# A change to a kernel

A Trainium2 kernel in raw Bass. Each change is traced through the code before it is run; then its result is given, and at the end why.

## The inputs

From the reference program:

~~~python
D_MODEL = 2048
BATCH = 1
SEQ = 256
DEPTH = 1
N_MIXERS = 3
D_FF = 4 * D_MODEL
D_PLE = 256
NORM_EPS = 1e-6
LN_EPS = 1e-5
NEG = -1e30
NSA_HEADS = 16
NSA_KV_HEADS = 4
NSA_HPG = NSA_HEADS // NSA_KV_HEADS
NSA_HEAD_DIM = D_MODEL // NSA_HEADS
NSA_CMP_LEN = 32
NSA_CMP_STRIDE = 16
NSA_CMP_HIDDEN = NSA_HEAD_DIM
NSA_SEL_LEN = 64
NSA_SEL_TOPK = 16
NSA_SEL_LOCAL = 2
NSA_WINDOW = 512
NSA_Q_BLOCK = 32
NSA_FORCE = 1e9
NSA_IN_WIDTH = NSA_HEADS * NSA_HEAD_DIM + 6 * NSA_KV_HEADS * NSA_HEAD_DIM + 3 * NSA_HEADS
CONV_WIDTH = 31
CONV_INNER = D_MODEL
GLA_HEADS = 4
GLA_DK = D_MODEL // 2 // GLA_HEADS
GLA_DV = D_MODEL // GLA_HEADS
GLA_GATE_RANK = 16
GLA_GATE_NORM = 16.0
GLA_CHUNK = 64
GLA_IN_WIDTH = 2 * GLA_HEADS * GLA_DK + 2 * GLA_HEADS * GLA_DV + GLA_GATE_RANK
MIX_WIDTH = D_MODEL
BLOCK = 128
EPS = 1e-6
SWA_HEADS = 16
SWA_KV_HEADS = 2
SWA_HEAD_DIM = 64
SWA_GROUP = SWA_HEADS // SWA_KV_HEADS
WINDOW = 128
REL_BUCKETS = 32
REL_MAX_DIST = 128
MLA_HEADS = 8
def setup_inputs(seed=0):
    out = dict(first_inputs(seed))
    for name, value in second_inputs(seed + 1).items():
        if name != "x":
            out[name + "_2"] = value
    return out
def setup_inputs(seed=0):
    import zlib
    import numpy as np
    out = dict(_drawn_inputs(seed))
    spreads = {}
    factors = {'norm_mix': 8.0,
     'norm_ffn': 3.435,
     'norm_ple': 200.0,
     'norm_final': 2.675,
     'nsa_cmp_pos_k': 8.0,
     'nsa_cmp_pos_v': 8.0,
     'b_mod_2': 3.643,
     'attn_norm_g_2': 8.0,
     'swa_sinks_2': 26.67,
     'rel_bias_2': 3.228,
     'mla_q_norm_g_2': 8.0,
     'mla_kv_norm_g_2': 8.0,
     'mlp_norm_g_2': 6.149,
     'final_norm_g_2': 21.9}
    for name, (base, spread) in spreads.items():
        noise = np.random.default_rng([zlib.crc32(name.encode()), seed]).standard_normal(out[name].shape)
        drawn = base * np.exp(spread * noise) if base else spread * noise
        out[name] = __import__('jax').numpy.asarray(drawn.astype(out[name].dtype))
    for name, factor in factors.items():
        out[name] = (out[name] * factor).astype(out[name].dtype)
    return out
~~~

## The kernel

This version passes the check below. Parts that the changes do not touch are left out, as marked.

~~~python
from contextlib import ExitStack, contextmanager
import concourse.bass as bass
from concourse import mybir
import numpy as np
F32 = mybir.dt.float32
F32R = mybir.dt.float32r
BF16 = mybir.dt.bfloat16
ALU = mybir.AluOpType
ACT = mybir.ActivationFunctionType
AX = mybir.AxisListType
P = 128
S = 256
D = 2048
T = S // P
KC = D // P
# ... lines 16 to 22 left out
NSA_HEADS, NSA_G, DH = 16, 4, 128
HPG = NSA_HEADS // NSA_G
CMP_LEN, CMP_STRIDE = 32, 16
N_CMP = (S - CMP_LEN) // CMP_STRIDE + 1
CPAD = 32
# ... lines 28 to 30 left out
GT = 3 * P
SLOTS = 4
# ... lines 33 to 38 left out
    def at(self, sem, ahead=0):
        v = self.n.get(sem, 0) + ahead
        return self.reg * self.per[sem] + v if self.reg is not None and self.per.get(sem) else v
    def next(self, sem, k=1):
# ... lines 43 to 46 left out
    before = dict(counts.n)
# ... lines 48 to 55 left out
def program(nc, a):
    with ExitStack() as ctx:
        base = (nc.sbuf_base + 63) // 64 * 64
        cursor = [base]
        def place(name, shape, dt=F32, at=None):
            size = int(np.prod(shape[1:])) * (2 if dt == BF16 else 4)
            where = cursor[0] if at is None else at
            if at is None:
                cursor[0] += (size + 31) // 32 * 32
            assert where + size <= nc.sbuf_usable_end, (name, where + size)
            return nc.alloc_sbuf_tensor_at(name, shape, dt, offset=where)
# ... lines 67 to 74 left out
        xs = place("xs", [P, KC, 2, S], F32R)
# ... lines 76 to 79 left out
        kcmp = place("kcmp", [P, NSA_G, CPAD], at=work + 4096)
        cstat = place("cstat", [P, 3, T * NSA_HEADS], at=work + 4608)
        hid = place("hid", [P, NSA_G, 7 * CPAD], at=work)
        gsum = place("gsum", [3 * NSA_HEADS, 2, S], at=work + 5120)
        csig = place("csig", [P, NSA_G, N_CMP], at=work + 3584)
        M = area(24576)
        G = area(16384)
        U = area(43008)
        modraw = place("modraw", [P, 2, D], at=M)
        modacc = place("modacc", [P, D], at=M + 16384)
        prob = place("prob", [P, 2, 12 * P], at=M)
        probT = place("probT", [P, 2, 12 * P], at=M + 12288)
        blk = place("blk", [P, CMP_LEN, NSA_G, N_CMP], at=G)
# ... lines 93 to 98 stand in the diff
        vtok = place("vtok", [P, 2, T, NW], at=U + 32768)
        xn = place("xn", [P, T, D], at=U)
        vrow = place("vrow", [P, 3, P], at=U + 32768)
        gainrow = place("gainrow", [P, D], at=U + 16384)
        embed = place("embed", [P, T, D], at=U + 24576)
# ... lines 104 to 111 left out
        tok = place("tok", [P, T, 832], at=G)
        cqs = place("cqs", [P, 3, 2, S], F32R, at=G + 6656)
        ckvs = place("ckvs", [P, 1, 2, S], F32R, at=G + 12800)
# ... lines 115 to 119 left out
        gain1 = place("gain1", [P, D], at=G)
        gain2 = place("gain2", [P, D], at=G + 8192)
        toes = place("toes", [P, SWA_HEADS // 4, 4, S], at=xs_at + KC // 2 * 2 * S * 4)
        ident = place("ident", [P, P])
# ... lines 124 to 130 left out
        gates = place("gates", [P, T, 3 * NSA_HEADS])
        cmask = place("cmask", [P, 2, T, N_CMP])
# ... lines 133 to 140 left out
        COL = dict(mix=0, ffn=16, ple=32, attn=48, mlp=64, c=80, q=96, kv=99, b=P, k=P + 96, v=2 * P)
        onehot = place("onehot", [BUCKETS, P], at=U + 40960)
        relb = place("relb", [BUCKETS, SWA_HEADS], at=U + 41472)
        table = place("table", [SWA_HEADS, GT], at=G + 12288)
        tmp = place("tmp", [P, 2, S], at=work)
        ps = ctx.enter_context(nc.psum_tensor("ps", [P, 8, 512], F32))
        modrow = place("modrow", [6 * KC, P], at=work + 4096)
        rows_scratch = nc.dram_tensor("modulation_rows", [6 * KC, P], F32).ap()
        scratch = nc.dram_tensor("bias_by_distance", [SWA_HEADS, GT], F32).ap()
        def sem(name):
            return ctx.enter_context(nc.semaphore(name))
# ... lines 152 to 161 left out
        bias_placed, bias_sum, bias_table, bias_stored = sem("bias_placed"), sem("bias_sum"), sem("bias_table"), sem("bias_stored")
# ... lines 163 to 165 left out
        scaled_a, scaled_v, turned, x_upper, x_ready = sem("scaled_a"), sem("scaled_v"), sem("turned"), sem("x_upper"), sem("x_ready")
        mod_cols = sem("mod_cols")
        gain_landed, p_landed, p_turned, p_upper, p_ready = sem("gain_landed"), sem("p_landed"), sem("p_turned"), sem("p_upper"), sem("p_ready")
        pv_done = sem("pv_done")
        ple_gate = sem("ple_gate")
        mod_turned, mod_rows, mod_rows_stored, gain_row = sem("mod_turned"), sem("mod_rows"), sem("mod_rows_stored"), sem("gain_row")
# ... lines 172 to 177 stand in the diff
        toe_landed = [sem(f"toe_landed{i}") for i in range(4)]
        sink_gap = sem("sink_gap")
        lat_squares, lat_rms, lat_scaled, lat_turned, lat_upper, lat_ready = sem("lat_squares"), sem("lat_rms"), sem("lat_scaled"), sem("lat_turned"), sem("lat_upper"), sem("lat_ready")
        v_stored = sem("v_stored")
        pads_ready, krope_ready, kv_done, queries_copied = sem("pads_ready"), sem("krope_ready"), sem("kv_done"), sem("queries_copied")
        roped, heads_turned, heads_copied = sem("roped"), sem("heads_turned"), sem("heads_copied")
# ... lines 184 to 194 left out
        NSA_Q = NSA_HEADS * DH
# ... lines 196 to 205 left out
        def gate_view(t, g, branch):
            return gates[:, t, :].rearrange("p (h b) -> p h b", b=3)[:, HPG * g:HPG * g + HPG, branch]
        NSA_JOBS = [("nsa", g, b) for g in range(NSA_G) for b in range(2)]
# ... lines 209 to 213 left out
        def _(sp):
# ... lines 215 to 221 left out
            def unit(src, K, N, frees=(lower_ready, 2)):
# ... lines 223 to 226 left out
                dst = raw[:, slot, 0:K * N].rearrange("p (k n) -> p k n", n=N)
                sp.dma_start(dst, src).then_inc(landed[slot], 16)
# ... lines 229 to 238 left out
            def group(w, col, row=0, n=NW, mods=None):
                for j in range(4):
                    k = row + 4 * j
                    rows = bass.ds(k, 4) if not isinstance(row, int) else slice(k, k + 4)
                    cols = bass.ds(col, n) if not isinstance(col, int) else slice(col, col + n)
                    unit(w[:, rows, cols], 4, n)
                    if mods and j >= 2:
                        mod_unit(*mods[j - 2])
# ... lines 247 to 312 left out
        def _(pool):
# ... lines 314 to 334 left out
            nc.gpsimd.tensor_copy(ident_b[:], ident[:]).then_inc(consts, 1)
# ... lines 336 to 342 left out
            pool.dma_start(scratch, table[:]).then_inc(bias_stored, 16)
            pool.wait_ge(bias_stored, 16)
# ... lines 345 to 359 left out
            for i in range(4):
                src = bass.AP(scratch.tensor, 4 * i * GT, [[1, P], [GT, 4], [1, 2 * P]])
                pool.dma_start(toes[:, i], src).then_inc(toe_landed[i], 16)
            pool.wait_ge(pv_done, len(NSA_JOBS) + 4)
            for m, gain in ((2, gain1), (5, gain2)):
                src = bass.AP(rows_scratch.tensor, m * D, [[0, P], [1, D]])
                pool.dma_start(gain[:], src).then_inc(gain_row, 16)
# ... lines 367 to 369 left out
        def _(act):
# ... lines 371 to 375 left out
            def split(K, N, spec, first):
# ... lines 377 to 384 left out
                src = slot_view(raw, slot, K, N)[:, k0:k0 + nk, n0:n0 + nn]
                dst = slot_view(upper, st["step"] % SLOTS, nk, nn)
                nc.scalar.activation(dst, src, ACT.Copy).then_inc(upper_ready, 1)
# ... lines 388 to 392 left out
            def group(before=(), n=NW, start=0):
                for s in range(start, 8):
                    split(4, n, std_steps(n)[s % 2], s % 2 == 0)
                    if 2 <= s < 2 + len(before):
                        before[s - 2](s + 1)
# ... lines 398 to 401 left out
            def copy_half(parity):
                def f(ahead):
                    group_summed(ahead)
                    act.wait_ge(evacuated, c.at("groups"))
                    nc.scalar.activation(half[:], ps[:, 4 * parity:4 * parity + 4, S:2 * S],
                                         ACT.Copy).then_inc(half_copied, 1)
                    c.next("groups")
                return f
            def first_half(ahead):
                group_summed(ahead)
                nc.scalar.activation(half[:], ps[:, 0:4, S:2 * S], ACT.Copy).then_inc(half_copied, 1)
                c.next("groups")
            def upper_hidden(g):
                def f(ahead):
                    act.wait_ge(squared, c.next(squared))
                    nc.scalar.activation(hidden[:, 4 * g:4 * g + 4, 0, :], summed[:],
                                         ACT.Copy).then_inc(hidden_upper, 1)
# ... lines 419 to 456 left out
            def rescale(norms):
                for t in range(T):
                    if t:
                        act.wait_ge(scaled_v, 4 * norms)
                    nc.scalar.activation(h[:, t, :], h[:, t, :], ACT.Copy,
                                         scale=norm[:, 2, 2 + t:3 + t]).then_inc(h_rescaled, 1)
            def to_features(gain, shift=None, ahead=SLOTS):
                act.wait_ge(rstd_ready, c.at(rstd_ready))
                b0 = 4 * ((st_groups() + 1) % 2)
                def scale(q):
                    nc.scalar.activation(xn[:, 0, q * NW:(q + 1) * NW], h[:, 0, q * NW:(q + 1) * NW], ACT.Copy,
# ... lines 468 to 470 left out
                for b in range(BANKS):
# ... lines 472 to 476 left out
                    for k in (2 * b, 2 * b + 1):
                        src = ps[:, b0 + b % 4, S * (k % 2):S * (k % 2) + S]
                        if shift is None:
                            op = nc.scalar.activation(xs[:, k, 0, :], src, ACT.Copy, scale=gain[:, k:k + 1])
                        else:
                            op = nc.scalar.activation(xs[:, k, 0, :], src, ACT.Identity, scale=gain[:, k:k + 1],
# ... lines 483 to 506 left out
            def hidden_sigmoid(i):
                def f(ahead):
                    act.wait_ge(direct_used, 3 * i + 2)
                    nc.scalar.activation(csig[:], ps[:, 2, 0:NSA_G * N_CMP], ACT.Sigmoid).then_inc(cmp_sigmoid, 1)
                return f
            def gates_half(ahead):
                group_summed(ahead)
                nc.scalar.activation(gsum[:, 0, :], ps[0:48, 4, S:2 * S], ACT.Copy).then_inc(gate_half, 1)
            def gates_sigmoid(ahead):
                act.wait_ge(gate_turned, 1)
                nc.scalar.activation(gates[:], ps[:, 5, 0:2 * P].rearrange("p (t n) -> p t n", t=T)[:, :, 0:48],
                                     ACT.Sigmoid).then_inc(gate_ready, 1)
            def pause(ahead):
                pass
# ... lines 521 to 527 stand in the diff
            act.wait_ge(c_shifted, 1)
            cp = cprob[:].rearrange("p t h n -> p (t h) n")[:, :, 0:N_CMP]
            nc.scalar.activation(cp, cp, ACT.Exp).then_inc(c_exp, 1)
            def compressed_turned():
                link(nc.scalar.activation(norm[:, 1, 2:3], eps[:, 0:1], ACT.Sigmoid))
                hidden_sigmoid(1)(0)
                act.wait_ge(c_turned, 1)
                nc.scalar.activation(cprobT[:].rearrange("p g s -> p (g s)"), ps[:, 1:3, :].rearrange("p b n -> p (b n)"),
                                     ACT.Copy).then_inc(c_prob, 1)
            def job_exps(n, kind, scale):
                for t in range(T):
                    act.wait_ge(bias_ready, c.next(bias_ready))
                    if kind == "swa":
                        v = stat[:, 4, n % 2, HPG * t:HPG * t + HPG]
                        nc.scalar.activation(v, v, ACT.Exp)
                    for j in range(HPG):
                        w = P * (t + 1)
                        sb = banks_of(kind)[0]
                        src = ps[:, sb, P * j:P * j + P] if t == 0 else ps[:, sb + 1 + j // 2, S * (j % 2):S * (j % 2) + S]
                        o = P * HPG * t + w * j
                        col = HPG * t + j
                        op = nc.scalar.activation(prob[:, n % 2, o:o + w], src, ACT.Exp,
# ... lines 550 to 552 left out
            def job_turned(n, kind):
# ... lines 554 to 557 left out
                nc.scalar.activation(probT[:, n % 2, :], ps[:, tb:tb + 3, :].rearrange("p b n -> p (b n)"),
                                     ACT.Copy).then_inc(probT_ready, 1)
# ... lines 560 to 566 left out
            def attention(jobs, base, scale_of, after_first=None):
                for n in range(len(jobs) + 2):
# ... lines 569 to 576 left out
                    if n >= 2:
                        part = mix_parts(jobs, n - 2, base)
                        if part:
                            k, m, src = part
                            act.wait_ge(pv_done, base + n - 1)
                            nc.scalar.activation(xs[:, k:k + m, 0, :], src, ACT.Copy).then_inc(mix_upper, 1)
            SCALE = {"nsa": DH ** -0.5, "swa": 1.0, "mla": QK ** -0.5}
# ... lines 584 to 586 left out
            def pin_upper(ahead):
                act.wait_ge(p_turned, 1)
                nc.scalar.activation(pin[:, :, 0, :], ps[:, 2, :].rearrange("p (k s) -> p k s", s=S),
                                     ACT.Copy).then_inc(p_upper, 1)
# ... lines 591 to 651 left out
            def latent_upper(ahead):
                for k in range(4):
                    act.wait_ge(lat_turned, k // 2 + 1)
                    dst = cqs[:, k, 0, :] if k < 3 else ckvs[:, 0, 0, :]
                    op = nc.scalar.activation(dst, ps[:, 2 + k // 2, S * (k % 2):S * (k % 2) + S], ACT.Copy,
# ... lines 657 to 659 left out
            def heads_out(turn, dst, b, n):
                act.wait_ge(heads_turned, turn)
                nc.scalar.activation(dst, ps[:, b:b + n, :].rearrange("p b n -> p (b n)"), ACT.Copy).then_inc(heads_copied, 1)
# ... lines 663 to 678 left out
            for s in range(2):
# ... lines 680 to 684 left out
                nc.scalar.activation(half[:], ps[:, 0:4, S:2 * S], ACT.Copy).then_inc(half_copied, 1)
                none(0)
                if s == 0:
                    for v in range(2):
# ... lines 689 to 692 left out
                        nc.scalar.activation(vb[:, :, 4 * v:4 * v + 4, :],
                                             ps[:, 4 + 2 * v:6 + 2 * v, :].rearrange("p t (h d) -> p t h d", d=VD),
                                             ACT.Copy).then_inc(v_stored, 1)
# ... lines 696 to 708 left out
        def _(dve):
# ... lines 710 to 714 left out
            def split(K, N, spec, first):
# ... lines 716 to 719 left out
                src = slot_view(raw, slot, K, N)[:, k0:k0 + nk, n0:n0 + nn]
                up, low = (slot_view(x, st["step"] % SLOTS, nk, nn) for x in (upper, lower))
                nc.vector.tensor_tensor(low, src, up, ALU.subtract).then_inc(lower_ready, 1)
# ... lines 723 to 737 left out
            def store_mod(m):
                dve.wait_ge(mod_summed, c.next(mod_summed))
                if isinstance(m, int):
                    dst, b = modcol[:, m, :], vcol[:, COL["b"] + KC * m:COL["b"] + KC * (m + 1)]
                else:
                    dst, b = modcol[:, bass.ds(m, 1), :].rearrange("p a k -> p (a k)"), vcol[:, bass.ds(m * KC + COL["b"], KC)]
# ... lines 744 to 747 left out
                nc.vector.tensor_tensor(dst, modsum[:].rearrange("p a k -> p (a k)"), b, ALU.add).then_inc(mod_stored, 1)
# ... lines 749 to 751 left out
            def group(before=(), n=NW, mods=None, store=None, at=(3, 6), start=0):
                for s in range(start, 8):
                    split(4, n, std_steps(n)[s % 2], s % 2 == 0)
                    if 2 <= s < 2 + len(before):
                        before[s - 2](s + 1)
                    if s == 3 and store is not None:
                        store_mod(store)
                    if mods is not None and s in at:
                        add_mod(mods + (s == at[1]))
# ... lines 761 to 773 left out
            def square(parity):
                def f(ahead):
# ... lines 776 to 778 left out
                    nc.vector.scalar_tensor_tensor(summed[:], summed[:], 0.0, summed[:], ALU.max,
                                                   ALU.mult).then_inc(squared, 1)
# ... lines 781 to 789 left out
            def add_rows(parity, g, gain=None):
                def f(ahead):
# ... lines 792 to 797 left out
                    gv = gain[:, g * NW:(g + 1) * NW].unsqueeze(1).to_broadcast([P, T, NW])
                    sv = half[:].rearrange("p (t a) s -> p t (a s)", t=T)
                    link(nc.vector.tensor_tensor(sv, rows_of(parity), gv, ALU.mult))
                    done(nc.vector.tensor_tensor(hv, sv, hv, ALU.add))
                return f
            def copy_rows(parity, dst):
                def f(ahead):
                    group_summed(ahead)
                    done(nc.vector.tensor_copy(dst, rows_of(parity)[:, :, 0:dst.shape[-1]]))
                return f
            def square_piece(i, junk, sem_):
                o, n = PIECES[i]
                v = h[:, 1, o:o + n]
                nc.vector.tensor_tensor_reduce(junk[:, 0:n], v, v, 1.0, 0.0, ALU.mult, ALU.add,
# ... lines 812 to 818 left out
            def mean(pieces):
                dve.wait_ge(squares, c.next(squares))
                nc.vector.tensor_reduce(norm[:, 0, 0:2], sumsq[:, :, 0:pieces], AX.X, ALU.add).then_inc(mean_ready, 1)
# ... lines 822 to 828 left out
            def scale_tile(shift=None, gain=None):
                for q in range(4):
                    nc.vector.tensor_scalar(xn[:, 1, q * NW:(q + 1) * NW], h[:, 1, q * NW:(q + 1) * NW],
                                            norm[:, 2, 1:2], None, ALU.mult).then_inc(scaled_v, 1)
                if shift is not None:
                    nc.vector.scalar_tensor_tensor(affine[:], shift[1], 1.0, gain, ALU.add, ALU.mult).then_inc(mod_cols, 1)
                    dve.wait_ge(mod_cols, c.next(mod_cols))
            def to_features(gain, shift=None, ahead=SLOTS, mods=None):
                b0 = 4 * ((c.n.get("groups", 0) + 1) % 2)
                for b in range(BANKS):
                    dve.wait_ge(x_upper, c.next(x_upper))
                    for k in (2 * b, 2 * b + 1):
                        src = ps[:, b0 + b % 4, S * (k % 2):S * (k % 2) + S]
                        if shift is None:
                            op = nc.vector.scalar_tensor_tensor(xs[:, k, 1, :], src, gain[:, k:k + 1], xs[:, k, 0, :],
                                                                ALU.mult, ALU.subtract)
                        else:
                            op = nc.vector.tensor_scalar(tmp[:, k % 2, :], src, affine[:, k:k + 1],
                                                         shift[0][:, k:k + 1], ALU.mult, ALU.add)
                    if shift is not None:
                        link(op)
                        op = nc.vector.tensor_tensor(xs[:, 2 * b:2 * b + 2, 1, :], tmp[:], xs[:, 2 * b:2 * b + 2, 0, :],
# ... lines 851 to 859 left out
            def final_norm(gain_wait):
                dve.wait_ge(gain_landed, gain_wait)
                for t in range(T):
                    for o, n in HALVES:
                        nc.vector.scalar_tensor_tensor(h[:, t, o:o + n], h[:, t, o:o + n], norm[:, 2, t:t + 1],
                                                       gainrow[:, o:o + n], ALU.mult, ALU.mult).then_inc(h_ready, 1)
# ... lines 866 to 877 left out
            link(nc.vector.tensor_tensor(silu_c[:], silu_c[:], vcol[:, COL["c"]:COL["c"] + KC], ALU.mult))
# ... lines 879 to 886 left out
            def heads_out(parity, i):
                return columns_out(parity, heads[:, bass.ds(i * 4, 4), :])
# ... lines 889 to 899 left out
            def blocks(i, half_):
                def f(ahead):
                    src = heads[:, 16 + 4 * i:20 + 4 * i, :].rearrange("p g (m b) -> p g m b", b=CMP_STRIDE)
                    dst = blk[:, CMP_STRIDE * half_:CMP_STRIDE * (half_ + 1)].rearrange("p l g n -> p g n l")
                    o = COL["kv"[i]] + CMP_STRIDE * half_
                    for g in range(NSA_G):
                        op = nc.vector.tensor_tensor(dst[:, g], src[:, g, half_:half_ + N_CMP],
                                                     vcol[:, o:o + CMP_STRIDE].unsqueeze(1).to_broadcast([P, N_CMP, CMP_STRIDE]),
                                                     ALU.add)
# ... lines 909 to 911 left out
            def hidden_silu(i):
                def f(ahead):
                    dve.wait_ge(cmp_sigmoid, i + 1)
                    nc.vector.tensor_tensor(hid[:, :, 3 * CPAD:3 * CPAD + N_CMP],
                                            ps[:, 2, 0:NSA_G * N_CMP].rearrange("p (g n) -> p g n", n=N_CMP),
                                            csig[:], ALU.mult).then_inc(hid_ready, 1)
                return f
            def keys_out(ahead):
                dve.wait_ge(direct_used, 3)
                nc.vector.tensor_copy(kcmp[:].rearrange("p g n -> p (g n)"), ps[:, 3, 0:P]).then_inc(cmp_stored, 1)
            group([heads_out(1, 7), clear(hid[:]), clear(cprob[:]), bias_table_out, blocks(0, 0), blocks(0, 1)],
# ... lines 923 to 926 left out
            def gates_sum(ahead):
                dve.wait_ge(gate_half, 1)
                done(nc.vector.tensor_tensor(gsum[:, 1, :], ps[0:48, 4, 0:S], gsum[:, 0, :], ALU.add))
                own_before()
                nc.vector.tensor_copy(gsum[:, 0, :], gsum[:, 1, :]).then_inc(gate_sum, 1)
            group([hidden_silu(0), gates_sum, keys_out, blocks(1, 0), blocks(1, 1)])
            st["unit"] += 3
# ... lines 934 to 942 stand in the diff
                                    ALU.subtract).then_inc(c_shifted, 1)
            copy_rows(0, vtok[:, 1])(0)
            def compressed_probs():
                dve.wait_ge(c_exp, 1)
                link(nc.vector.tensor_reduce(cstat[:, 1, :], flat, AX.X, ALU.add))
                link(nc.vector.reciprocal(cstat[:, 2, :], cstat[:, 1, :]))
                dve.wait_ge(gate_ready, 1)
                dve.wait_ge(bias_stored, 16)
                link(nc.vector.tensor_tensor(cstat[:, 2, :].rearrange("p (t h) -> p t h", t=T),
                                             cstat[:, 2, :].rearrange("p (t h) -> p t h", t=T),
                                             gates[:].rearrange("p t (h b) -> p t h b", b=3)[:, :, :, 0], ALU.mult))
                for t in range(T):
                    op = nc.vector.tensor_tensor(cprob[:, t, :, 0:N_CMP], cprob[:, t, :, 0:N_CMP],
                                                 cmask[:, 1, t].unsqueeze(1).to_broadcast([P, NSA_HEADS, N_CMP]), ALU.mult)
                link(op)
                nc.vector.tensor_tensor(flat, flat, cstat[:, 2, :].unsqueeze(2).to_broadcast([P, T * NSA_HEADS, N_CMP]),
                                        ALU.mult).then_inc(c_scaled, 1)
# ... lines 960 to 964 left out
            def mix_lower(jobs, n):
# ... lines 966 to 969 left out
                if kind == "swa":
                    k, w, src = 2 * i, 2, ps[:, 6 + i % 2, :].rearrange("p (c s) -> p c s", s=S)
                else:
                    k, w = (4 * i if kind == "nsa" else 8 + 4 * i), 4
                    src = ps[:, 6:8, :].rearrange("p b (c s) -> p (b c) s", s=S)
                nc.vector.tensor_tensor(xs[:, k:k + w, 1, :], src, xs[:, k:k + w, 0, :],
                                        ALU.subtract).then_inc(mix_ready, 1)
            def attention(jobs, base, after_bias={}, after_probs={}):
                for n in range(len(jobs)):
# ... lines 979 to 981 left out
                    scale = {"nsa": DH ** -0.5, "swa": 1.0, "mla": QK ** -0.5}[kind]
                    for t in range(T):
                        dve.wait_ge(scores, 2 * m + 1 + t)
                        src = (ps[:, sb, :].rearrange("p (h k) -> p h k", k=P) if t == 0 else
                               ps[:, sb + 1:sb + 3, :].rearrange("p b (h k) -> p (b h) k", k=S))
                        top = stat[:, 0, par, HPG * t:HPG * t + HPG]
                        link(nc.vector.tensor_reduce(top, src, AX.X, ALU.max))
                        if kind == "swa":
                            sk = sinks[:, HPG * i:HPG * i + HPG]
                            link(nc.vector.tensor_tensor(top, top, sk, ALU.max))
                            nc.vector.tensor_tensor(stat[:, 4, par, HPG * t:HPG * t + HPG], sk, top, ALU.subtract)
                        nc.vector.tensor_scalar(stat[:, 1, par, HPG * t:HPG * t + HPG], top, -scale, None,
                                                ALU.mult).then_inc(bias_ready, 1)
# ... lines 995 to 1001 left out
                    if kind == "swa":
                        link(nc.vector.tensor_tensor(stat[:, 2, par, :], stat[:, 2, par, :], stat[:, 4, par, :], ALU.add))
                    link(nc.vector.reciprocal(stat[:, 3, par, :], stat[:, 2, par, :]))
                    if kind == "nsa":
                        for t in range(T):
                            v = stat[:, 3, par, 4 * t:4 * t + 4]
                            op = nc.vector.tensor_tensor(v, v, gate_view(t, i, 1 + b), ALU.mult)
                        link(op)
                    for t in range(T):
                        w = P * (t + 1)
                        v = prob[:, par, 512 * t:512 * t + 4 * w].rearrange("p (h k) -> p h k", k=w)
                        r = stat[:, 3, par, 4 * t:4 * t + 4].unsqueeze(2).to_broadcast([P, 4, w])
                        op = nc.vector.tensor_tensor(v, v, r, ALU.mult)
# ... lines 1015 to 1073 left out
            def gated(g):
                def f(ahead):
                    sv, hv = half[:].rearrange("p (t a) s -> p t (a s)", t=T), h[:, :, g * NW:(g + 1) * NW]
                    dve.wait_ge(ple_gate, c.next(ple_gate))
                    link(nc.vector.tensor_tensor(sv, sv, embed[:, :, g * NW:(g + 1) * NW], ALU.mult))
# ... lines 1079 to 1085 left out
            def regained(g):
                def f(ahead):
# ... lines 1088 to 1092 left out
                    nc.vector.tensor_tensor(hv, hv, gainrow[:, g * NW:(g + 1) * NW].unsqueeze(1).to_broadcast([P, T, NW]),
                                            ALU.mult).then_inc(gained, 1)
# ... lines 1095 to 1097 left out
            def mean_of_both():
# ... lines 1099 to 1101 left out
                nc.vector.scalar_tensor_tensor(norm[:, 0, 0:2], norm[:, 0, 2:4], EPS, norm[:, 0, 0:2], ALU.mult,
                                               ALU.add).then_inc(mean_ready, 1)
# ... lines 1104 to 1151 left out
            def latent_lower(ahead):
                for k in range(4):
                    dve.wait_ge(lat_upper, k // 2 + 1)
                    up, low = (cqs[:, k, j, :] if k < 3 else ckvs[:, 0, j, :] for j in range(2))
                    nc.vector.scalar_tensor_tensor(low, ps[:, 2 + k // 2, S * (k % 2):S * (k % 2) + S],
                                                   vcol[:, COL["q"] + k:COL["q"] + k + 1], up,
                                                   ALU.mult, ALU.subtract).then_inc(lat_ready, 1)
# ... lines 1159 to 1215 left out
        def _(pe):
            c = Counts()
            st = dict(step=0)
            mm = nc.tensor.matmul
# ... lines 1220 to 1232 left out
            def rows(x, par, k, kk, up, low, first, last):
                n = up.shape[-1]
                for t in range(T):
                    out = ps[:, 4 * par + t, 0:n]
                    xu, xl = (x[:, k, j, t * P:(t + 1) * P] for j in range(2))
                    mm(out, xu, up[:, kk, :], start=first, stop=False)
                    mm(out, xu, low[:, kk, :], start=False, stop=False)
                    op = mm(out, xl, up[:, kk, :], start=False, stop=last)
                return op
            def columns(x, par, s, up, low):
                for kk in range(2):
                    k = 2 * s + kk
                    both = x[:, k].rearrange("p j s -> p (j s)")
                    for f in range(4):
                        mm(ps[:, 4 * par + f, :], up[:, kk, f * P:(f + 1) * P], both, start=(k == 0), stop=False,
                           skip_group_check=True)
                for kk in range(2):
                    k = 2 * s + kk
                    for f in range(4):
                        op = mm(ps[:, 4 * par + f, 0:S], low[:, kk, f * P:(f + 1) * P], x[:, k, 0, :],
                                start=False, stop=(k == KC - 1), skip_group_check=True)
                return op
            def tokens(x, par, s, up, low):
# ... lines 1256 to 1259 left out
            def group(form, x, n=NW, ready=None, between=None):
                p = st["par"] = (st["par"] + 1) % 2
                bank_free(p)
                for s in range(8):
                    if ready:
                        ready(s)
                    up, low = step(2, n)
                    form(x, p, s, up, low).then_inc(step_used, 1)
                    if between and s in between:
                        between[s]()
            st["par"] = 1
            def group_turned(form, norms):
# ... lines 1272 to 1276 left out
                def turn(b):
# ... lines 1278 to 1280 left out
                    for k in (2 * b, 2 * b + 1):
                        for t in range(T):
                            o = S * (k % 2) + t * P
                            op = nc.tensor.transpose(ps[:, b0 + b % 4, o:o + P], xn[:, t, k * P:(k + 1) * P], ident[:])
# ... lines 1285 to 1287 left out
                for s in range(8):
                    pe.wait_ge(x_ready, BANKS * norms + s + 1)
                    up, low = step(2, NW)
                    form(xs, p, s, up, low).then_inc(step_used, 1)
                    if s + 4 < BANKS:
                        turn(s + 4)
            def sum_mod(wait, before=-1):
                pe.wait_ge(mod_added, wait)
                pe.wait_ge(evacuated, c.at("groups", before))
                for k in range(KC):
                    op = nc.tensor.transpose(ps[:, (2, 3, 6, 7)[k // 4], k % 4 * P:(k % 4 + 1) * P],
                                             modacc[:, k * P:(k + 1) * P], ident[:])
# ... lines 1300 to 1302 left out
            for j, n in ((0, 100), (1, P), (2, CMP_LEN)):
                op = nc.tensor.transpose(ps[:, 0, j * P:j * P + n], vrow[0:n, j, :], ident[0:n, 0:n])
            op.then_inc(rows_turned, 1)
            group_turned(columns, 0)
            group(columns, xs)
            with loop(pe, c, 3, {lower_ready: 16, "groups": 2}):
                group(columns, xs)
                group(columns, xs)
            def sums_and_bias():
                sum_mod(KC)
                pe.wait_ge(aux_landed, 16 * 5)
                mm(ps[0:SWA_HEADS, 4, 0:P], relb[:], onehot[:], start=True, stop=True).then_inc(bias_sum, 1)
# ... lines 1315 to 1319 left out
            def hidden_layer(i):
                pe.wait_ge(blk_ready, i + 1)
                for l in range(CMP_LEN):
                    op = mm(ps[:, 2, 0:NSA_G * N_CMP], raw_weights(UNITS[i][l // 16], l % 16),
                            blk[:, l].rearrange("p g n -> p (g n)"), start=(l == 0), stop=(l == CMP_LEN - 1))
                    if l % 16 == 15:
                        op.then_inc(direct_used, 1)
            def compressed_keys():
                w = raw_weights(UNITS[0][2], 0)
                pe.wait_ge(hid_ready, 1)
# ... lines 1330 to 1339 stand in the diff
                for t in range(T):
                    op = nc.tensor.transpose(ps[:, 5, P * t:P * t + 48], gsum[:, 0, t * P:(t + 1) * P], ident[0:48, 0:48])
                op.then_inc(gate_turned, 1)
            group(tokens, xs, between={1: sums_and_bias})
            st["par"] = 1
            bank_free(1)
            pe.wait_ge(bias_table, 1)
            up, low = step(KC, 48)
            for k in range(KC):
                mm(ps[0:48, 4, :], up[:, k, :], xs[:, k].rearrange("p j s -> p (j s)"), start=(k == 0), stop=False,
                   skip_group_check=True)
                op = mm(ps[0:48, 4, 0:S], low[:, k, :], xs[:, k, 0, :], start=False, stop=(k == KC - 1),
# ... lines 1352 to 1358 stand in the diff
                w = raw_weights(UNITS[1][2], 0)
                pe.wait_ge(hid_ready, 2)
                for g in range(NSA_G):
                    for j in range(HPG):
                        op = mm(ps[:, (0, 1, 6, 7)[g], j * DH:(j + 1) * DH], hid[:, g, (3 - j) * CPAD:(7 - j) * CPAD], w,
# ... lines 1364 to 1366 left out
            def score(n, kind, i, b):
# ... lines 1368 to 1370 left out
                for t in range(T):
# ... lines 1372 to 1374 left out
                    for j in range(HPG):
                        out = ps[:, sb, P * j:P * j + P] if t == 0 else ps[:, sb + 1 + j // 2, S * (j % 2):S * (j % 2) + S]
                        first = j == 0 if t == 0 else j % 2 == 0
                        hh = HPG * i + j
                        if kind == "nsa":
                            pairs = [(heads[:, hh, t * P:(t + 1) * P], heads[:, 24 + 4 * b + i, 0:w])]
                        elif kind == "swa":
                            pairs = [(qa[:, hh // 2, t * P:(t + 1) * P], ka[:, i // 2, hh % 2, 0:w])]
                        else:
                            pairs = [(qn[:, hh, t * P:(t + 1) * P], kn[:, hh, 0:w]),
                                     (qr[:, hh // 2, t * P:(t + 1) * P], kr[:, hh % 2, 0:w])]
                        for q, k in pairs:
                            op = mm(out, q, k, start=first, stop=False, skip_group_check=True)
                            first = False
                        if kind == "swa":
                            for kt in range(t + 1):
                                x0 = P * (t - kt)
                                op = mm(out[:, P * kt:P * kt + P], toes[:, i, j, x0:x0 + P], flip[:], start=False,
                                        stop=True, skip_group_check=True)
                    if kind != "swa":
                        mask = causal_b[:].unsqueeze(1)
                        if t == 0:
                            op = mm(ps[:, sb, :], ident_b[:], mask.to_broadcast([P, 4, P]), start=False, stop=True, skip_group_check=True)
                        else:
                            for b_ in (1, 2):
                                out = ps[:, sb + b_, :].rearrange("p (h k) -> p h k", k=S)[:, :, P:S]
                                op = mm(out, ident_b[:], mask.to_broadcast([P, 2, P]), start=False, stop=True, skip_group_check=True)
                    op.then_inc(scores, 1)
            def turn_probs(n, kind):
# ... lines 1404 to 1407 left out
                for j in range(HPG):
                    bank, o = tb + j // 2, S * (j % 2)
                    p = prob[:, n % 2, :]
                    nc.tensor.transpose(ps[:, bank, o:o + P], p[:, P * j:P * j + P], ident[:])
                    nc.tensor.transpose(ps[:, bank, o + P:o + S], p[:, 512 + S * j:512 + S * j + P], ident[:])
                    op = nc.tensor.transpose(ps[:, tb + 2, P * j:P * j + P], p[:, 512 + S * j + P:512 + S * j + S], ident[:])
                op.then_inc(prob_turned, 1)
            def mix(n, kind, i, b):
# ... lines 1416 to 1422 left out
                for j in range(HPG):
                    hh = HPG * i + j
# ... lines 1425 to 1429 left out
                    else:
                        out = ps[:, 6 + j // 2, S * (j % 2):S * (j % 2) + S]
                        first = j % 2 == 0 and not b
                        v = [vtok[:, b, kt, i * DH:(i + 1) * DH] if kind == "nsa" else vb[:, kt, hh, :] for kt in range(T)]
                    if kind == "nsa" and not b:
                        mm(out, vcmp[:, hh, :], cprobT[:, i, :], start=first, stop=False, skip_group_check=True)
                        first = False
                    mm(out, v[0], probT[:, n % 2, S * j:S * j + S], start=first, stop=False, skip_group_check=True)
                    op = mm(out[:, P:S], v[1], probT[:, n % 2, 1024 + P * j:1024 + P * j + P], start=False, stop=True,
# ... lines 1439 to 1451 left out
            def product_behind(jobs, base, ready_at, also):
# ... lines 1453 to 1463 left out
                group(tokens, xs, ready=ready, between={0: behind_first, 1: behind_second, **also})
            def turn_compressed():
# ... lines 1466 to 1468 left out
                for g in range(NSA_G):
                    for t in range(T):
                        op = nc.tensor.transpose(ps[:, 1 + g // 2, S * (g % 2) + P * t:S * (g % 2) + P * t + P],
                                                 cprob[:, t, HPG * g:HPG * g + HPG, :].rearrange("p h n -> p (h n)"), ident[:])
# ... lines 1473 to 1476 left out
            def turn_inputs():
                pe.wait_ge(p_landed, 16)
                for k in range(2):
                    for t in range(T):
                        o = S * k + t * P
                        op = nc.tensor.transpose(ps[:, 2, o:o + P], prow[:, t, k * P:(k + 1) * P], ident[:])
                op.then_inc(p_turned, 1)
            product_behind(NSA_JOBS, 0, {0: 1, 2: 2, 4: 3, 6: 4}, {2: turn_inputs})
            for g in range(1, NG):
                group(tokens, xs)
            def quarter(norms, between):
                for g in range(NG):
                    if g == 0 and norms is not None:
                        group_turned(columns, norms)
                    else:
                        group(columns, xs)
# ... lines 1493 to 1497 left out
            def ffn(norms, modulated):
                def between():
# ... lines 1500 to 1521 left out
            def turn_modulation():
                pe.wait_ge(mod_stored, 6)
                nc.tensor.transpose(ps[0:6 * KC, 2, 0:P], modcol[:].rearrange("p m k -> p (m k)"),
                                    ident[:]).then_inc(mod_turned, 1)
# ... lines 1526 to 1645 left out
~~~

## The check

Each version is built for the chip and then run in the instruction-level simulator with its race detector on. The run must end, and the outputs must be finite and agree with the reference within bounds. A version can fail by a data race, a semaphore race, a deadlock, NaN or inf, wrong values, a read of memory that it has not written, or a refusal by the build. The simulator fills memory that was never written with NaN and refuses most reads of bytes that still belong to an earlier tile.

## Change 1, to the kernel above

~~~diff
--- before.py
+++ after.py
@@ -93,6 +93,7 @@
         vcmp = place("vcmp", [P, NSA_HEADS, DH], at=G)
         cprob = place("cprob", [P, T, NSA_HEADS, CPAD], at=G + 8192)
         cprobT = place("cprobT", [P, NSA_G, S], at=G + 12288)
+        crows = place("crows", [P, 2, 2 * S], at=G + 12288)
         pin = place("pin", [P, 2, 2, S], F32R, at=G)
         hidden = place("hidden", [P, KC, 2, S], F32R, at=U)
         heads = place("heads", [P, 32, S], at=U)
@@ -172,6 +173,7 @@
         blk_ready, cmp_hidden, cmp_sigmoid, hid_ready = sem("blk_ready"), sem("cmp_hidden"), sem("cmp_sigmoid"), sem("hid_ready")
         cmp_out, cmp_stored = sem("cmp_out"), sem("cmp_stored")
         gate_half, gate_sum, gate_turned, gate_ready = sem("gate_half"), sem("gate_sum"), sem("gate_turned"), sem("gate_ready")
+        c_rows, c_copied = sem("c_rows"), sem("c_copied")
         c_scores, c_shifted, c_exp, c_scaled, c_turned, c_prob = sem("c_scores"), sem("c_shifted"), sem("c_exp"), sem("c_scaled"), sem("c_turned"), sem("c_prob")
         scores, bias_ready, exps, prob_ready = sem("scores"), sem("bias_ready"), sem("exps"), sem("prob_ready")
         prob_turned, probT_ready, mixed, mix_upper, mix_ready = sem("prob_turned"), sem("probT_ready"), sem("mixed"), sem("mix_upper"), sem("mix_ready")
@@ -521,7 +523,12 @@
             group([copy_half(1)])
             split(KC, 48, (0, KC, 0, 48), True)
             direct_units()
-            group([hidden_sigmoid(0), gates_half, pause, gates_sigmoid])
+            def scores_out(ahead):
+                act.wait_ge(bias_stored, 16)
+                act.wait_ge(c_rows, 1)
+                nc.scalar.activation(crows[:].rearrange("p u n -> p (u n)"), ps[:, 6:8, :].rearrange("p b n -> p (b n)"),
+                                     ACT.Copy).then_inc(c_copied, 1)
+            group([hidden_sigmoid(0), gates_half, pause, gates_sigmoid, pause, scores_out])
             direct_units()
             for _ in range(3):
                 none(0)
@@ -934,9 +941,11 @@
             dve.wait_ge(c_scores, 1)
             flat = cprob[:].rearrange("p t h n -> p (t h) n")[:, :, 0:N_CMP]
             for t in range(T):
-                op = nc.vector.scalar_tensor_tensor(
-                    cprob[:, t, :, 0:N_CMP], ps[:, 7, S * t:S * t + S].rearrange("p (h n) -> p h n", n=16)[:, :, 0:N_CMP],
-                    DH ** -0.5, cmask[:, 0, t].unsqueeze(1).to_broadcast([P, NSA_HEADS, N_CMP]), ALU.mult, ALU.add)
+                for j in range(HPG):
+                    src = ps[:, 6 + t, P * j:P * j + P].rearrange("p (g n) -> p g n", n=CPAD)[:, :, 0:N_CMP]
+                    dst = cprob[:, t].rearrange("p (g j) n -> p g j n", g=NSA_G)[:, :, j, 0:N_CMP]
+                    op = nc.vector.scalar_tensor_tensor(
+                        dst, src, DH ** -0.5, cmask[:, 0, t].unsqueeze(1).to_broadcast([P, NSA_G, N_CMP]), ALU.mult, ALU.add)
             link(op)
             link(nc.vector.tensor_reduce(cstat[:, 0, :], flat, AX.X, ALU.max))
             nc.vector.tensor_tensor(flat, flat, cstat[:, 0, :].unsqueeze(2).to_broadcast([P, T * NSA_HEADS, N_CMP]),
@@ -1330,10 +1339,18 @@
                 mm(ps[:, 3, 0:P], w, hid[:, :, 3 * CPAD:4 * CPAD], start=True, stop=True).then_inc(direct_used, 1)
             def compressed_scores():
                 pe.wait_ge(cmp_stored, 1)
+                for u in range(2):
+                    for g in range(NSA_G):
+                        op = mm(ps[CPAD * g:CPAD * g + CPAD, 6 + u, :], kcmp[:, g, :],
+                                heads[:, HPG * g + 2 * u:HPG * g + 2 * u + 2, :].rearrange("p h s -> p (h s)"),
+                                start=True, stop=True)
+                op.then_inc(c_rows, 1)
+            def turn_scores():
+                pe.wait_ge(c_copied, 1)
                 for t in range(T):
-                    for hh in range(NSA_HEADS):
-                        op = mm(ps[:, 7, S * t + 16 * hh:S * t + 16 * hh + N_CMP], heads[:, hh, t * P:(t + 1) * P],
-                                kcmp[:, hh // HPG, 0:N_CMP], start=True, stop=True)
+                    for j in range(HPG):
+                        o = S * (j % 2) + t * P
+                        op = nc.tensor.transpose(ps[:, 6 + t, P * j:P * j + P], crows[:, j // 2, o:o + P], ident[:])
                 op.then_inc(c_scores, 1)
             def turn_gates():
                 pe.wait_ge(gate_sum, 1)
@@ -1352,7 +1369,7 @@
                         skip_group_check=True)
             op.then_inc(step_used, 1)
             hidden_layer(0)
-            group(tokens, xs, between={1: compressed_keys, 3: turn_gates, 5: compressed_scores})
+            group(tokens, xs, between={1: compressed_keys, 3: turn_gates, 5: compressed_scores, 7: turn_scores})
             def compressed_values():
                 pe.wait_ge(evacuated, c.at("groups"))
                 pe.wait_ge(c_shifted, 1)
~~~

### Trace

1. The diff, hunk by hunk.
- `crows`, [P, 2, 512] F32, 4096 bytes at G+12288, over `cprobT` and `table`.
- Two semaphores, `c_rows` and `c_copied`.
- ACT: the second group gains `pause, scores_out`. It waits `bias_stored` 16 and `c_rows` 1, copies banks 6 and 7 to `crows`, and increments `c_copied`.
- DVE: two mask-add ops on bank 7 become eight ops on banks 6 and 7.
- PE: `compressed_scores` makes eight matmuls into banks 6 and 7 at partitions 0/32/64/96. `turn_scores` waits `c_copied`, makes eight transposes, and increments `c_scores`.
- PE: `between` gains `7: turn_scores`.

2. Space. `crows` takes 2·512·4 = 4096 bytes, so it spans G+12288 to G+16384, the end of G. It is placed by `at=`, so the cursor does not grow. `cprob` is 2·16·32·4 = 4096 bytes from G+8192 and ends at G+12288. `blk` is 32·4·15·4 = 7680 bytes from G. Neither touches `crows`.

3. Does the ACT write hit `table` while it is in use? `table` is 16 partitions × 1536 bytes at G+12288. DVE writes it, and Pool reads it in `pool.dma_start(scratch, table[:]).then_inc(bias_stored, 16)`. ACT's new `act.wait_ge(bias_stored, 16)` needs the full count, which by the Trainium skill's DMA page means all the data has landed, so the source has been read. The table write precedes that DMA through `bias_table`; the Pool lines just before the DMA are left out. Closed as far as printed.

4. Does `cprobT` overwrite `crows` too early? ACT writes `cprobT` after `c_turned`. That follows PE's transposes of `cprob`, which come later in PE order than `turn_scores`. `cprob` itself is also built only after `c_scores`, which the last transpose of `crows` increments. MATMULs complete in program order, so all eight reads of `crows` are finished. The line `act.wait_ge(c_turned, 1)` closes it.

5. Operands of the new matmuls. `kcmp[:, g, :]` is [128, 32] F32. `heads[:, 4g+2u:4g+2u+2, :]` flattens to [128, 512] F32. The output is [32, 512], one full bank. For g=0, u=0 it uses partitions 0..31 and heads 0,1. For g=2, u=1 it uses partitions 64..95 and heads 10,11. For g=3, u=1 it uses partitions 96..127 and heads 14,15. The Trainium skill's tensor-engine page permits output start partitions 0/32/64/96, the start choosing the column tile. K is the full 128, so there is one row tile and no clash between row tiles in a bank.

6. Are columns 15..31 of `kcmp` written? `keys_out` copies `ps[:, 3, 0:P]`, all 128 columns. Those come from `hid[:, :, 3 * CPAD:4 * CPAD]`, where 15 columns are written by `hidden_silu` and the other 17 come from `clear(hid[:])`. They are finite zeros. Each bank then holds 4·32 = 128 written partitions by 512 columns, so `crows` is complete.

7. Do the `start=True` flags damage neighbours? By the Trainium skill's PSUM page, the cleared region is the bank times the written quadrants, and only bits are cleared. Each (u, g) pair owns its own bank and quadrant, and each is a single-matmul group. Nothing accumulates, and the same holds for the transposes.

8. Index mapping. `crows` partition 32g+n, unit u, column 256·a+s holds head 4g+2u+a. `turn_scores` takes `crows[:, j // 2, S*(j%2)+t*P : +P]`. For t=0, j=0 that is unit 0, columns 0..127, head 4g. For t=1, j=1 it is unit 0, columns 384..511, head 4g+1, second half. For t=1, j=3 it is unit 1, columns 384..511, head 4g+3. The output is bank 6+t, columns 128j+32g+n. DVE reads `ps[:, 6 + t, P*j:P*j+P]` as (g n) with n=32, first 15, giving [P,4,15]. The destination `(g j) n`, fixed at j, is head 4g+j, also [P,4,15]. The mask broadcasts to the same shape. Values agree with the old layout, and there is one PSUM input per DVE instruction.

9. Could bank 6 still belong to someone when the matmuls start? The last wide user is the columns group read by `heads_out(1, 7)`, then `sum_mod` into banks 2, 3, 6, 7. `sum_mod` waits `evacuated`. Its data are consumed by `store_mod` on DVE, whose final op reads `modsum`; the reduction's lines are left out. `keys_out` comes in a later DVE group, DVE is strict FIFO, and PE waits `cmp_stored`. Bank 7 already depended on this same chain, and bank 6 joins it.

10. The running group. `st["par"] = 1` followed by `group` gives p=0. The body of `tokens` is left out, but `copy_rows(0, ...)` collects the product at parity 0. The gate product is in bank 4, its transpose in 5, the hidden layer in 2, keys in 3. Banks 6 and 7 are free while ACT reads them and PE performs steps 6 and 7. The transposes reuse 6 and 7 only after `pe.wait_ge(c_copied, 1)`, an increment on the ACT copy itself.

11. Is there a wait cycle? ACT's `before[s-2]` puts `scores_out` at s=7, after split 7. It waits `c_rows`, produced after PE step 5. PE step 5 needs splits up to 5, already issued by ACT; DVE makes its own splits without needing `scores_out`. `compressed_scores` needs `cmp_stored`, from `keys_out` at DVE s=4, which needs `direct_used` 3 from PE s=1. PE step 7 needs ACT split 7, which precedes `scores_out`. Split 7 needs the slot of step 3, released before `compressed_scores`. PE then waits `c_copied`, and ACT has all it needs, provided `bias_stored` arrives. `table` was finished before the gate product (`pe.wait_ge(bias_table, 1)`). No cycle appears.

12. Does `gates_sigmoid` still match? It is index 3, s=5, after `turn_gates` at PE s=3. Inserting `pause` at s=6 alters nothing.

13. Next writers of banks 6 and 7. `compressed_values` writes banks 0, 1, 6, 7 after `pe.wait_ge(c_shifted, 1)`. That increment follows `link(op)` on the last of the eight DVE reads, and DVE runs in order, so the reads of bank 6 at t=0 are also over. A collision is excluded.

14. Semaphores. `c_rows` and `c_copied` each have one increment and one wait, with no clear printed. `c_scores` keeps one increment, now on the last transpose. `bias_stored` gains a waiter and no new increment. Two more semaphores against the 256 on the core, of which some are reserved, is small growth, though the total is not printed.

15. Weighing. No fault follows from the printed lines. The riskiest new access is the ACT write of `crows` over `table`, closed by `act.wait_ge(bias_stored, 16)`. Next is the matmul output at partition 96, which the hardware rules allow, though a builder check could differ. The expectation is a pass.

Verdict before the run: it passes the check (chance of passing: 80 in 100).

### Result

The version passed the check. It also gave the right result on a Trainium2 chip.

## Why change 1 passed

A near version failed with a data race:

~~~text
RaceCondition: Single-core race (core 0)
WRITE(crows_69) without proper synchronization with prior op READ(table_117) that updates bias_stored to 16, but this WRITE only waited on bias_stored >= 0. The prior op is SDMA packets on SWDGE queue 0 (qPoolDynamic) engines 0,1,2,3,4,5,6,7,8,9,10,11,12,13,14,15 (#5 on engine 0).
Prior Instruction I-1402 :  PL DMACopy wait:S[bias_table]>=1 out=[dt.float32@bias_by_distance_set:[[384, 16], [1, 384]]] in=[dt.float32@table_117_set:[[384, 16], [1, 384]]] queue=qPoolDynamic mode=Copy oob_is_err=True cce_op=AluOpType.bypass single_packet=False ant_dge_precooked=False  update:S[bias_stored]+=16
[cut]
~~~

From that version to this one:

~~~diff
--- before.py
+++ after.py
@@ -525,4 +525,5 @@
             direct_units()
             def scores_out(ahead):
+                act.wait_ge(bias_stored, 16)
                 act.wait_ge(c_rows, 1)
                 nc.scalar.activation(crows[:].rearrange("p u n -> p (u n)"), ps[:, 6:8, :].rearrange("p b n -> p (b n)"),
@@ -941,9 +942,9 @@
             flat = cprob[:].rearrange("p t h n -> p (t h) n")[:, :, 0:N_CMP]
             for t in range(T):
-                for g in range(NSA_G):
-                    src = ps[:, 6 + t, :].rearrange("p (j n) -> p j n", n=NSA_G * CPAD)[:, :, CPAD * g:CPAD * g + N_CMP]
+                for j in range(HPG):
+                    src = ps[:, 6 + t, P * j:P * j + P].rearrange("p (g n) -> p g n", n=CPAD)[:, :, 0:N_CMP]
+                    dst = cprob[:, t].rearrange("p (g j) n -> p g j n", g=NSA_G)[:, :, j, 0:N_CMP]
                     op = nc.vector.scalar_tensor_tensor(
-                        cprob[:, t, HPG * g:HPG * g + HPG, 0:N_CMP], src, DH ** -0.5,
-                        cmask[:, 0, t].unsqueeze(1).to_broadcast([P, HPG, N_CMP]), ALU.mult, ALU.add)
+                        dst, src, DH ** -0.5, cmask[:, 0, t].unsqueeze(1).to_broadcast([P, NSA_G, N_CMP]), ALU.mult, ALU.add)
             link(op)
             link(nc.vector.tensor_reduce(cstat[:, 0, :], flat, AX.X, ALU.max))
~~~

`crows` and `table` both start at G+12288, and Pool's `pool.dma_start(scratch, table[:]).then_inc(bias_stored, 16)` reads `table`. The new ACT copy writes those bytes. In the kernel before the change, the first later writer was `cprobT`. It was protected through DVE's `dve.wait_ge(bias_stored, 16)` in `compressed_probs`, followed by the `c_scaled`/`c_turned` chain. `scores_out` runs well ahead of that chain. Its other wait, `c_rows`, comes from PE, whose `pe.wait_ge(bias_table, 1)` proves only that `table` was written, not that the DMA has read it.

The near version lacked `act.wait_ge(bias_stored, 16)`. Its message names exactly this pair: WRITE(crows_69) against READ(table_117), with "only waited on bias_stored >= 0". The added line waits for the full count, which the DMA skill page equates with all data having landed, so the source has been read.

The DVE rewrite between the two versions selects the same PSUM columns, 128j+32g+n, for head 4g+j. The message does not concern it. Two of the other new hand-offs are closed by `c_copied` before the transposes overwrite banks 6 and 7, and by `c_shifted` before `compressed_values` does.

The trace in hindsight. The forecast was right. Step 3 decided it: it found `crows` over `table` and closed it with the full `bias_stored` count, and step 15 ranked that access first. Step 3 left open the Pool lines before the DMA; the near message prints the DMA's `wait:S[bias_table]>=1`. Step 4 did not name DVE's own `bias_stored` wait, which had protected `cprobT`. Step 9's history of banks 6 and 7, step 10's `tokens` body and the `c_turned` increment in step 4 rest partly on left-out lines. The simulator pass settles the builder doubt about partition 96 and reports no race or deadlock there; the chip run separately gave the right result.

To carry over. When a new buffer is laid over one that a DMA reads, check that its first writer, on its own engine or through a chain of waits, follows that DMA's full completion count. A semaphore showing that the source was written does not show that it has been read.
